# A change to a kernel

A Trainium2 kernel in Tile. Each change is traced through the code before it is run; then its result is given, and at the end why.

## The inputs

From the reference program:

~~~python
D_MODEL = 1024
BATCH = 1
SEQ = 512
DEPTH = 1
CHUNK = 64
HGRN_WIDTH = D_MODEL // 2
CONV_WIDTH = D_MODEL - HGRN_WIDTH
HGRN_EXPAND = 128
HGRN_HEADS = HGRN_WIDTH // HGRN_EXPAND
HGRN_HEAD_V = HGRN_WIDTH // HGRN_HEADS
CONV_KERNEL = 31
IN_COLS = 4 * HGRN_WIDTH + 2 * CONV_WIDTH
N_EXPERTS = 16
N_EXPERT_GROUPS = 4
EXPERTS_PER_GROUP = N_EXPERTS // N_EXPERT_GROUPS
TOP_K = 2
D_EXPERT = D_MODEL // 2
ALPHA = (2 * DEPTH) ** 0.25
BETA = (8 * DEPTH) ** -0.25
EPS = 1e-5
kernel_name = "hybrid_hgrn2_conformer_conv_grouped_moe_deepnorm"
_first_inputs = setup_inputs
_narrow_inputs = setup_inputs
~~~

The reference program's inputs, by name, type and shape:

~~~text
x: float32 [1, 512, 1024]
c: float32 [1, 1024]
ada_w: float32 [1, 1024, 6144]
ada_b: float32 [1, 6144]
w_in: float32 [1, 1024, 3072]
b_in: float32 [1, 3072]
hgrn_lb: float32 [1, 512]
hgrn_norm_w: float32 [1, 128]
conv_w: float32 [1, 31, 512]
conv_b: float32 [1, 512]
conv_ln_g: float32 [1, 512]
conv_ln_b: float32 [1, 512]
w_out: float32 [1, 1024, 1024]
b_out: float32 [1, 1024]
ln1_g: float32 [1, 1024]
ln1_b: float32 [1, 1024]
router_w: float32 [1024, 16]
router_bias: float32 [16]
w_gate: float32 [1, 16, 1024, 512]
w_up: float32 [1, 16, 1024, 512]
w_down: float32 [1, 16, 512, 1024]
ln2_g: float32 [1, 1024]
ln2_b: float32 [1, 1024]
~~~

## The kernel

This version passes the check below. Parts that the changes do not touch are left out, as marked.

~~~python
import math
from contextlib import ExitStack
from types import SimpleNamespace
import concourse.bass as bass
import concourse.tile as tile
from concourse import mybir
F32 = mybir.dt.float32
F32R = mybir.dt.float32r
F16 = mybir.dt.float16
BF16 = mybir.dt.bfloat16
I32 = mybir.dt.int32
AF = mybir.ActivationFunctionType
OP = mybir.AluOpType
AX = mybir.AxisListType
ET = mybir.EngineType
PSUM = bass.MemoryType.PSUM
# ... lines 17 to 20 left out
ALPHA = 2.0 ** 0.25
EPS = 1e-5
def bcast_rows(ap, n, parts=128):
    return bass.AP(tensor=ap.tensor, offset=ap.offset, ap=[[0, parts], [1, n]])
def router(nc, tc, K, work, psum, lg_ps):
    v, g, s = nc.vector, nc.gpsimd, nc.scalar
    sg = work.tile([128, 4, 16], F32, name="sg")
    for t in range(4):
        s.activation(sg[:, t, :], lg_ps[t], AF.Sigmoid)
    sb = work.tile([128, 4, 4, 4], F32, name="sb")
    sb16 = sb.rearrange("p t g e -> p t (g e)")
    v.tensor_tensor(sb16, sg, K.rbias[:, None, :].to_broadcast([128, 4, 16]), op=OP.add)
# ... lines 33 to 36 left out
    for d in (1, 2, 3):
        n = 4 - d
        v.tensor_tensor(cmp[:, :, :n], sbm[:, :, d:], sbm[:, :, :n], op=OP.is_gt)
        v.tensor_tensor(rank[:, :, :n], rank[:, :, :n], cmp[:, :, :n], op=OP.add)
        v.tensor_tensor(rank[:, :, d:], rank[:, :, d:], cmp[:, :, :n], op=OP.subtract)
# ... lines 42 to 46 left out
    v.tensor_reduce(gs.rearrange("p t g -> p (t g)"), tmp, axis=AX.X, op=OP.add)
    gm = work.tile([128, 4], F32, name="gm")
    v.tensor_reduce(gm, gs, axis=AX.X, op=OP.max)
    eq = work.tile([128, 4, 4], F32, name="eq")
    v.tensor_tensor(eq, gs, gm[:, :, None].to_broadcast([128, 4, 4]), op=OP.is_equal)
    v.tensor_tensor(eq, eq, K.gcode[:, None, :].to_broadcast([128, 4, 4]), op=OP.mult)
    v.tensor_reduce(gm, eq, axis=AX.X, op=OP.max)
    v.tensor_tensor(eq, eq, gm[:, :, None].to_broadcast([128, 4, 4]), op=OP.is_equal)
    v.tensor_tensor(sel, sel, eq.rearrange("p t g -> p (t g)")[:, :, None].to_broadcast([128, 16, 4]), op=OP.mult)
# ... lines 56 to 62 left out
    v.tensor_tensor(code, sel3, K.eidx[:, None, :].to_broadcast([128, 4, 16]), op=OP.mult)
    hi = work.tile([128, 4], F32, name="hi")
    v.tensor_reduce(hi, code, axis=AX.X, op=OP.max)
    sel1 = work.tile([128, 4, 16], F32, name="sel1")
    v.tensor_tensor(sel1, code, hi[:, :, None].to_broadcast([128, 4, 16]), op=OP.is_equal)
# ... lines 68 to 70 left out
    v.tensor_reduce(ws[:, 0, :], wv, axis=AX.X, op=OP.add)
    v.tensor_tensor(wv, sel1, sg, op=OP.mult)
    v.tensor_reduce(ws[:, 1, :], wv, axis=AX.X, op=OP.add)
# ... lines 74 to 76 left out
    v.tensor_tensor(ws[:, 0, :], ws[:, 0, :], ws[:, 1, :], op=OP.subtract)
# ... lines 78 to 86 left out
    v.tensor_tensor(K.cnt, cnt, K.ebase, op=OP.subtract)
    pos = work.tile([128, 4, 16], F32, name="pos")
    v.tensor_tensor(pos, car, pc[:, 0, :].rearrange("p (t e) -> p t e", t=4), op=OP.add)
    slot = work.tile([128, 2, 4], F32, name="slot")
    ps_ = work.tile([128, 4, 16], F32, name="ps_")
    v.tensor_tensor(ps_, sel3, pos, op=OP.mult)
    v.tensor_reduce(slot[:, 0, :], ps_, axis=AX.X, op=OP.add)
    v.tensor_tensor(ps_, sel1, pos, op=OP.mult)
    v.tensor_reduce(slot[:, 1, :], ps_, axis=AX.X, op=OP.add)
    v.tensor_tensor(slot[:, 0, :], slot[:, 0, :], slot[:, 1, :], op=OP.subtract)
    v.tensor_copy(K.slot, slot)
    for n, iot, dst, nc_ in ((32, K.iota32, K.dst32, 256), (64, K.iota64, K.dst64, 128)):
        parts = 128 // n
        loi = work.tile([128, 2, 4], I32, name="loi", bufs=2)
        lo = work.tile([128, 2, 4], F32, name="lo", bufs=2)
        col = work.tile([128, 2, 4], F32, name="col", bufs=2)
        v.tensor_scalar(loi, K.slot, n - 1, None, op0=OP.bitwise_and)
        v.tensor_copy(lo, loi)
        v.tensor_tensor(col, slot, lo, op=OP.subtract)
        pi = psum.tile([128, nc_], F32, name="pi")
        i = 0
        for k in range(2):
            for t in range(4):
                oh = work.tile([128, 128], F16, name="oh", bufs=3)
                v.tensor_scalar(oh, iot, lo[:, k, t:t + 1], None, op0=OP.is_equal)
                rh = work.tile([128, nc_], F16, name=f"rh{n}", bufs=3)
                v.tensor_scalar(rh, K.iotac[:, 0:256:n // 32], col[:, k, t:t + 1], K.tokc[:, k, t:t + 1],
                                op0=OP.is_equal, op1=OP.mult)
                nc.tensor.matmul(pi, oh, rh, start=i == 0, stop=i == 7)
                i += 1
        tc_ = parts / 4.0
        pad = work.tile([128, nc_], F32, name=f"pad{n}")
        v.tensor_scalar(pad, pi, 0.0, K.pad32 if n == 32 else K.pad64, op0=OP.is_equal, op1=OP.mult)
        if n == 32:
            v.scalar_tensor_tensor(dst, pi, K.qm4, pad, op0=OP.add, op1=OP.add)
            v.tensor_scalar(K.idx, dst, 2047, None, op0=OP.bitwise_and)
        else:
            half = work.tile([128, nc_], F32, name="half")
            v.tensor_scalar(half, pi, 0.5, K.hm2, op0=OP.mult, op1=OP.add)
            v.tensor_tensor(dst, half, pad, op=OP.add)
def moe_consts(nc, K, C, W):
    v, g = nc.vector, nc.gpsimd
    io = W.tile([128, 256], I32, name="io")
    g.iota(io[:, :128], pattern=[[1, 128]], base=0, channel_multiplier=-1)
    K.ident = C.tile([128, 128], F32, name="ident")
    v.tensor_scalar(K.ident, io[:, :128], 0.0, None, op0=OP.is_equal)
    K.tri = C.tile([128, 128], BF16, name="tri")
    v.tensor_scalar(K.tri, io[:, :128], 0.0, None, op0=OP.is_gt)
    K.onesb = C.tile([128, 128], BF16, name="onesb")
# ... lines 136 to 151 stand in the diff
    K.tokc = C.tile([128, 2, 4], F32, name="tokc")
    v.tensor_copy(K.tokc, io4)
    io5 = W.tile([128, 1], I32, name="io5")
    g.iota(io5, pattern=[[0, 1]], base=0, channel_multiplier=1)
    K.qm4 = C.tile([128, 1], F32, name="qm4")
    K.hm2 = C.tile([128, 1], F32, name="hm2")
    K.pad32 = C.tile([128, 1], F32, name="pad32")
    K.pad64 = C.tile([128, 1], F32, name="pad64")
    for q in range(4):
        v.memset(K.qm4[32 * q:32 * q + 32], float(q - 4))
        v.memset(K.hm2[32 * q:32 * q + 32], float(q // 2 - 2))
    v.tensor_copy(K.pad32, io5)
    v.tensor_copy(K.pad64, io5)
    v.tensor_scalar(K.pad32, K.pad32, K.qm4, 4096.0, op0=OP.subtract, op1=OP.add)
    v.tensor_scalar(K.pad64, K.pad64, K.hm2, 2048.0, op0=OP.subtract, op1=OP.add)
    K.gcode = C.tile([128, 4], F32, name="gcode")
    K.rank0 = C.tile([128, 16, 4], F32, name="rank0")
    K.eidx = C.tile([128, 16], F32, name="eidx")
    K.ebase = C.tile([128, 16], F32, name="ebase")
# ... lines 171 to 176 left out
    K.rbias = C.tile([128, 16], F32, name="rbias")
    K.wk = C.tile([128, 2, 4], F32, name="wk")
    K.slot = C.tile([128, 2, 4], I32, name="slot_i")
    K.cnt = C.tile([128, 16], I32, name="cnt_i")
    K.rexp = C.tile([128, 4], F32, name="rexp")
    v.memset(K.rexp, -0.5)
def moe_tables(K, C):
    K.idx = C.tile([128, 256], I32, name="idx_i")
    K.dst32 = C.tile([128, 256], I32, name="dst32")
    K.dst64 = C.tile([128, 128], I32, name="dst64")
    K.g2q = C.tile([128, 256], F32, name="g2q")
    K.g2h = C.tile([128, 512], F32, name="g2h")
def moe_loads(nc, K, wp, w_gate, w_up, w_down):
    def load(e):
        gu, dn = [], []
        for k in range(8):
# ... lines 193 to 195 left out
            gu.append(w)
        for f in range(4):
            w = wp.tile([128, 1024], F32, name="wt")
            nc.sync.dma_start(w, w_down[e, f * 128:(f + 1) * 128, :])
            dn.append(w)
        return gu, dn
    return load
def moe(nc, tc, K, work, psum, wload, wpre, u2d, ysd):
    v, g, s, pe = nc.vector, nc.gpsimd, nc.scalar, nc.tensor
    u2q = u2d.rearrange("t (q c) -> (t q) c", q=4)
    W = dict(wpre)
    XE = [work.tile([128, 256], F32, name=f"xe{i}", bufs=1) for i in range(4)]
    HB = [work.tile([128, 256], F32, name=f"hb{i}", bufs=1) for i in range(4)]
    def gather(e, b):
        xg = work.tile([128, 256], F32, name="xg", bufs=6) if b < 2 else XE[b % 4]
        c = e * 16 + b
        g.indirect_dma_start(out=xg, out_offset=None, in_=u2q,
                             in_offset=bass.IndirectOffsetOnAxis(ap=K.idx[:, c:c + 1], axis=0))
        return xg
    def gu(e, b, xgs, hb):
# ... lines 216 to 219 left out
        pt = psum.tile([128, 2, 4, m], F32, name="pt", bufs=2)
        for i, xg in enumerate(xgs):
            for c in range(2):
                pe.transpose(pt[:, c, :, 32 * i:32 * i + 32], xg[:, c * 128:(c + 1) * 128], K.ident)
        xT = work.tile([128, 2, 4, m], F32, name="xT", bufs=2)
        v.tensor_copy(xT, pt)
        pg = psum.tile([128, 2, cw], F32, name="pg", bufs=2)
        wgu = W[e][0]
# ... lines 228 to 232 left out
        sl = work.tile([128, cw], F32, name="sl", bufs=2)
        s.activation(sl, pg[:, 0, :], AF.Silu)
        h = HB[hb][:, :cw]
        v.tensor_tensor(h, pg[:, 1, :], sl, op=OP.mult)
        return e, b, n, hb
    def dn(e, b, n, hb):
# ... lines 239 to 242 left out
        ph = psum.tile([128, n, 128], F32, name="ph", bufs=2)
        for c in range(n):
            pe.transpose(ph[:, c, :], h[:, c * 128:(c + 1) * 128], K.ident)
        hT = work.tile([128, n, 128], F32, name="hT", bufs=2)
        v.tensor_copy(hT, ph)
        dw = 1024 // nt
        po = psum.tile([128, dw], F32, name="po", bufs=2)
        wd = W[e][1]
        for f in range(4):
            j, c = divmod(f, n)
            for q in range(nt):
                pe.matmul(po[m * q:m * q + m, :], hT[:, c, j * m:j * m + m], wd[f][:, dw * q:dw * q + dw],
                          start=f == 0, stop=f == 3)
        o = work.tile([128, dw], F32, name="o", bufs=2)
        v.tensor_tensor(o, po, K.g2q if n == 1 else K.g2h, op=OP.mult)
        dst, c = (K.dst32, e * 16 + b) if n == 1 else (K.dst64, e * 8 + b // 2)
        g.indirect_dma_start(out=ysd.rearrange("r (q c) -> (r q) c", c=dw),
                             out_offset=bass.IndirectOffsetOnAxis(ap=dst[:, c:c + 1], axis=0), in_=o, in_offset=None)
    engines = (ET.PE, ET.Activation, ET.DVE, ET.Pool)
    def extras(e, first, second):
        n_e = nc.values_load(K.cnt[0:1, e:e + 1], engines=engines, min_val=0, max_val=512)
        def level(b, prev, xgs):
            hb = next(i for i in (0, 1) if i != prev[3])
# ... lines 266 to 287 left out
    for e in range(NE):
        if e + 2 < NE:
            if e + 2 not in W:
                W[e + 2] = wload(e + 2)
# ... lines 292 to 295 left out
def layer_stats(nc, K, work, z, n, tag):
    v = nc.vector
    st = work.tile([128, n // 512, 6], F32, name=tag + "st", bufs=2)
    for i in range(n // 512):
        v.bn_stats(st[:, i, :], z[:, i * 512:(i + 1) * 512])
    mv = work.tile([128, 3], F32, name=tag + "mv", bufs=2)
    v.bn_aggr(mv[:, 0:2], st.rearrange("p a b -> p (a b)"))
    v.tensor_scalar(mv[:, 1:2], mv[:, 1:2], EPS, None, op0=OP.add)
    nc.gpsimd.tensor_tensor(mv[:, 2:3], mv[:, 1:2], K.rexp[:, 0:1], op=OP.pow)
    return mv[:, 0:1], mv[:, 2:3]
def tail(nc, tc, K, work, ysd, out):
    v, g = nc.vector, nc.gpsimd
    rows = []
    for k in range(2):
        for t in range(4):
            r = work.tile([128, 1024], F32, name=f"r{k}", bufs=2)
            nc.sync.dma_start(r, ysd[k * 512 + t * 128:k * 512 + (t + 1) * 128, :])
            rows.append(r)
    for t in range(4):
        z = K.x1a[:, t, :]
        v.scalar_tensor_tensor(z, rows[t], K.wk[:, 0, t:t + 1], z, op0=OP.mult, op1=OP.add)
    for t in range(4):
        z = K.x1a[:, t, :]
        v.scalar_tensor_tensor(z, rows[4 + t], K.wk[:, 1, t:t + 1], z, op0=OP.mult, op1=OP.add)
        mean, rstd = layer_stats(nc, K, work, z, 1024, "f")
        y = work.tile([128, 1024], F32, name="yo", bufs=2)
        v.scalar_tensor_tensor(y, z, mean, K.ln2g, op0=OP.subtract, op1=OP.mult)
        v.scalar_tensor_tensor(y, y, rstd, K.ln2b, op0=OP.mult, op1=OP.add)
        nc.sync.dma_start(out[t * 128:(t + 1) * 128, :], y)
NCH = 8
# ... lines 326 to 334 stand in the diff
    rows = W.tile([128, 128], F32, name="rows")
    v.memset(rows, 0.0)
    names = [("b_in", 24), ("conv_b", 4), ("conv_ln_g", 4), ("conv_ln_b", 4), ("c", 8)]
    r = 0
    K.c0 = {}
    for nm, n in names:
        nc.gpsimd.dma_start(rows[r:r + n, :], I[nm].rearrange("o (r c) -> (o r) c", c=128))
        K.c0[nm] = r
        r += n
    pt = psum.tile([128, 512], F32, name="ms", bufs=4)
    nc.tensor.transpose(pt[:, :128], rows, K.ident)
    K.cols = C.tile([128, 64], F32, name="cols")
    v.tensor_copy(K.cols, pt[:, :64])
    cw = W.tile([31, 512], F32, name="cw")
    nc.gpsimd.dma_start(cw, I["conv_w"][0])
    pw = psum.tile([128, 512], F32, name="ms", bufs=4)
    for m in range(4):
        nc.tensor.transpose(pw[:, m * 31:(m + 1) * 31], cw[:, m * 128:(m + 1) * 128], K.ident[:31, :31])
    K.convw = C.tile([128, 4, 31], F32, name="convw")
    v.tensor_copy(K.convw.rearrange("p m j -> p (m j)"), pw[:, :124])
    K.nbf = C.tile([128, 4], F32, name="nbf")
    v.tensor_scalar(K.nbf, K.cols[:, 4:8], -1.0, None, op0=OP.mult)
def col(K, nm, i):
    c = K.c0[nm] + i
    return K.cols[:, c:c + 1]
def mixer(nc, tc, K, I, psum, A, modd, spill, u2d):
    v, g, s, pe = nc.vector, nc.gpsimd, nc.scalar, nc.tensor
    def ms():
        return psum.tile([128, 512], F32, name="ms", bufs=4)
    def pj():
        return psum.tile([128, 512], F32, name="pj", bufs=4)
    def t2():
        return A.tile([128, 512], F32, name="t2", bufs=T2)
    def q4():
        return A.tile([128, 1024], F32, name="q4", bufs=Q4)
    def q4pair():
        a = [q4() for _ in range(2)]
        return [a[i // 2][:, (i % 2) * 512:(i % 2 + 1) * 512] for i in range(4)]
    def w4():
        return A.tile([128, 1024], F32, name="w4", bufs=W4)
    cond = A.tile([128, 8], F32, name="cond")
    cc = K.cols[:, K.c0["c"]:K.c0["c"] + 8]
    s.activation(cond, cc, AF.Sigmoid)
    v.tensor_tensor(cond, cond, cc, op=OP.mult)
    condr = A.tile([128, 8, 32], F32, name="condr")
    v.tensor_copy(condr, cond[:, :, None].to_broadcast([128, 8, 32]))
    X = K.X
    U = A.tile([128, 16, 512], F32R, name="U")
    ab = I["ada_b"]
    def ada_steps(part, pa):
        for k in range(8):
            for hf in range(2):
                w = w4()
                c0 = part * 2048 + hf * 1024
                nc.sync.dma_start(w, I["ada_w"][k * 128:(k + 1) * 128, c0:c0 + 1024])
                for jj in range(2):
                    j = hf * 2 + jj
                    pe.matmul(pa[32 * j:32 * j + 32, :], condr[:, k, :], w[:, jj * 512:(jj + 1) * 512],
                              start=k == 0, stop=k == 7)
                yield
    def ada_bias(part):
        b_ = t2()
        g.dma_start(b_, bass.AP(tensor=ab.tensor, offset=ab.offset + part * 2048, ap=[[512, 4], [0, 32], [1, 512]]))
        return b_
    x_t = I["x"].rearrange("(t p) d -> t p d", p=128)
    xns = []
    for t in range(4):
        xt = q4()
        nc.sync.dma_start(xt, x_t[t])
        xns.append(xt)
    for t in range(4):
        mean, rstd = layer_stats(nc, K, A, xns[t], 1024, "x")
        v.tensor_scalar(xns[t], xns[t], mean, rstd, op0=OP.subtract, op1=OP.mult)
    for k in range(8):
        p = pj()
        for t in range(4):
            pe.transpose(p[:, t * 128:(t + 1) * 128], xns[t][:, k * 128:(k + 1) * 128], K.ident)
        s.activation(X[:, k, :], p, AF.Copy)
    pa = ms()
    for _ in ada_steps(0, pa):
        pass
    bias1 = ada_bias(0)
    mrow = t2()
    v.tensor_tensor(mrow, pa, bias1, op=OP.add)
    pm = ms()
    for c in range(4):
        pe.transpose(pm[:, c * 128:(c + 1) * 128], mrow[:, c * 128:(c + 1) * 128], K.ident)
    mcol = A.tile([128, 4, 4], F32, name="mcol")
    v.tensor_copy(mcol, pm.rearrange("p (c j r) -> p c j r", c=4, j=4)[:, :, :, 0])
    v.tensor_scalar(mcol[:, :, 2:4], mcol[:, :, 2:4], 1.0, None, op0=OP.add)
    for k in range(8):
        sh, sc = mcol[:, k % 4, k // 4:k // 4 + 1], mcol[:, k % 4, 2 + k // 4:3 + k // 4]
# ... lines 427 to 508 stand in the diff
        v.scalar_tensor_tensor(q_[h], pq[h], col(K, "b_in", h), sgm, op0=OP.add, op1=OP.mult)
    dec = A.tile([128, 4, NCH], F32, name="dec")
    ext = A.tile([128, 4, 2, NCH], F32, name="ext")
    def decays(h):
        b = bs[h]
        bf = b.rearrange("p c i -> p (c i)")
# ... lines 515 to 555 stand in the diff
                          for x in (p, q_[h], SC[h], K.cmask4))
        for t in range(4):
            sl = slice(t * 128, (t + 1) * 128)
            pe.matmul(p5[:, t, :, 1, :], kk_[h][:, sl], q5[:, t, :, 1, :], start=True, stop=True)
            for c in range(2):
                r = t * 128 + c * 64
                pe.matmul(p[64 * c:64 * c + 32, r:r + 32], kk_[h][:, r:r + 32], q_[h][:, r:r + 32], start=True, stop=True)
        for c in range(2):
# ... lines 564 to 580 stand in the diff
            sl = slice(t * 128, (t + 1) * 128)
# ... lines 582 to 588 stand in the diff
                pu = ms()
            t, r = c // 2, (c % 2) * 64
            u_ = pu[:, (c % 4) * 128:(c % 4 + 1) * 128]
            pe.matmul(u_, kT[r:r + 64, t * 128:(t + 1) * 128], vt[t][r:r + 64, h * 128:(h + 1) * 128],
                      start=True, stop=True)
            if c == 0:
# ... lines 595 to 602 stand in the diff
            pe.matmul(p[:, sl], SC[h][:, sl], vt[t][:, h * 128:(h + 1) * 128], start=True, stop=False,
                      skip_group_check=True)
            for i in range(2):
                c = 2 * t + i
# ... lines 607 to 618 stand in the diff
                                   so[t][:, h * 128:(h + 1) * 128], op0=OP.mult, op1=OP.mult)
        return ha
    def turn(h, ha):
# ... lines 622 to 656 stand in the diff
        v.tensor_tensor(mr, pa, b_, op=OP.add)
# ... lines 658 to 684 stand in the diff
    for nm, src in (("bo", I["b_out"]), ("g1", modd[0:2, :]), ("sh2", modd[2:4, :]), ("sc2", modd[4:6, :]),
                    ("l1g", I["ln1_g"]), ("l1b", I["ln1_b"])):
        bc[nm] = q4()
        g.dma_start(bc[nm], bcast_rows(src, 1024))
    g.tensor_tensor(bc["bo"], bc["bo"], bc["g1"], op=OP.mult)
# ... lines 690 to 737 stand in the diff
            for k in range(4):
                kk = hf * 4 + k
                pe.transpose(p[:, k * 128:(k + 1) * 128], u2[:, kk * 128:(kk + 1) * 128], K.ident)
            s.activation(uT[:, hf * 4:hf * 4 + 4, :], p.rearrange("p (k j) -> p k j", k=4), AF.Copy)
        pl = ms()
# ... lines 743 to 749 stand in the diff
    with tc.If(flag > 0):
        for h in range(4):
            v.memset(SC[h], 0.0)
        for h in range(4):
            bqk = []
            for i in range(3):
                t_ = t2()
                g.dma_start(t_, spill[i, h])
                bqk.append(t_)
            b, q, k = bqk
            for lv in range(7):
                x_ = t2()
                if lv:
                    n = 1 << (lv - 1)
                    nb = 256 // n
                    bv, qv, kv, xv = (t_.rearrange("p (b u n) -> p b u n", u=2, n=n) for t_ in (b, q, k, x_))
                    mid = bv[:, :, 0, n - 1:n].to_broadcast([128, nb, n])
                    v.tensor_tensor(xv[:, :, 1, :], bv[:, :, 1, :], mid, op=OP.subtract)
                    v.tensor_tensor(xv[:, :, 0, :], mid, bv[:, :, 0, :], op=OP.subtract)
                    s.activation(x_, x_, AF.Exp)
                    v.tensor_tensor(xv[:, :, 1, :], xv[:, :, 1, :], qv[:, :, 1, :], op=OP.mult)
                    v.tensor_tensor(xv[:, :, 0, :], xv[:, :, 0, :], kv[:, :, 0, :], op=OP.mult)
                    left = right = x_
                else:
                    left, right = k, q
                p = ms()
                for t in range(4):
                    sl = slice(t * 128, (t + 1) * 128)
                    pe.matmul(p[:, sl], left[:, sl], right[:, sl], start=True, stop=True)
                v.copy_predicated(SC[h].rearrange("p (t j) -> p t j", t=4), K.lmask[:, lv, None, :].to_broadcast([128, 4, 128]),
                                  p.rearrange("p (t j) -> p t j", t=4))
def mix_consts(nc, K, C, W):
    v, g = nc.vector, nc.gpsimd
    K.smask = C.tile([128, 512], BF16, name="smask")
    v.memset(K.smask, 1.0)
    v.memset(K.smask.rearrange("p (c i) -> p c i", i=64)[:, :, 0:1], 0.0)
    st = W.tile([128, 3, 128], I32, name="st")
    g.iota(st[:, 0, :], pattern=[[0, 128]], base=0, channel_multiplier=1)
    g.iota(st[:, 1, :], pattern=[[1, 128]], base=0, channel_multiplier=0)
    v.tensor_tensor(st[:, 2, :], st[:, 0, :], st[:, 1, :], op=OP.bitwise_xor)
# ... lines 790 to 796 stand in the diff
    for lv in range(1, 7):
        v.tensor_scalar(sh, st[:, 2, :], lv - 1, None, op0=OP.logical_shift_right)
        v.scalar_tensor_tensor(K.lmask[:, lv, :], sh, 1.0, lt, op0=OP.is_equal, op1=OP.mult)
        v.tensor_tensor(K.cmask, K.cmask, K.lmask[:, lv, :], op=OP.max)
    K.cmask4 = C.tile([128, 512], mybir.dt.uint8, name="cmask4")
    v.tensor_copy(K.cmask4.rearrange("p (t j) -> p t j", t=4), K.cmask[:, None, :].to_broadcast([128, 4, 128]))
    K.bvo = C.tile([128, 2, 512], F32, name="bvo")
    K.nw = C.tile([128, 128], F32, name="nw")
    K.lg = C.tile([128, 4, 16], F32, name="lg")
def hybrid(tc, ctx, I, out):
    nc = tc.nc
    K = SimpleNamespace()
    modd = nc.dram_tensor("modd", (8, 512), F32, kind="Internal").ap()
    spill = nc.dram_tensor("spill", (3, 4, 128, 512), F32, kind="Internal").ap()
    u2d = nc.dram_tensor("u2d", (T, D), F32, kind="Internal").ap()
    ysd = nc.dram_tensor("ysd", (2 * T + 64, D), F32, kind="Internal").ap()
    C = ctx.enter_context(tc.tile_pool(name="C", bufs=1))
    K.X = C.tile([128, 8, 512], F32, name="X")
    with tc.tile_pool(name="ps", bufs=1, space=PSUM) as ps:
        with tc.tile_pool(name="W", bufs=1) as W:
            moe_consts(nc, K, C, W)
            mix_consts(nc, K, C, W)
            load_smalls(nc, K, C, W, ps, I)
        b = I["b_in"]
# ... lines 821 to 827 stand in the diff
        moe_tables(K, tb)
        nc.gpsimd.dma_start(K.g2q, bass.AP(tensor=modd.tensor, offset=modd.offset + 6 * 512, ap=[[256, 4], [0, 32], [1, 256]]))
        nc.gpsimd.dma_start(K.g2h, bass.AP(tensor=modd.tensor, offset=modd.offset + 6 * 512, ap=[[512, 2], [0, 64], [1, 512]]))
        load = moe_loads(nc, K, wp, I["w_gate"][0], I["w_up"][0], I["w_down"][0])
        pre = {0: load(0), 1: load(1)}
        with tc.tile_pool(name="rp", bufs=1, space=PSUM) as rp, tc.tile_pool(name="rw", bufs=1) as rw:
            router(nc, tc, K, rw, rp, [K.lg[:, t, :] for t in range(4)])
        with tc.tile_pool(name="mp", bufs=1, space=PSUM) as mp, tc.tile_pool(name="mw", bufs=1) as mw:
            moe(nc, tc, K, mw, mp, load, pre, u2d, ysd)
    with tc.tile_pool(name="tw", bufs=1) as tw:
        K.ln2g = tw.tile([128, D], F32, name="ln2g")
        K.ln2b = tw.tile([128, D], F32, name="ln2b")
        nc.scalar.dma_start(K.ln2g, bcast_rows(I["ln2_g"], D))
        nc.scalar.dma_start(K.ln2b, bcast_rows(I["ln2_b"], D))
        tail(nc, tc, K, tw, ysd, out)
_INS = ["x", "c", "ada_w", "ada_b", "w_in", "b_in", "hgrn_norm_w", "conv_w", "conv_b", "conv_ln_g", "conv_ln_b",
        "w_out", "b_out", "ln1_g", "ln1_b", "router_w", "router_bias", "w_gate", "w_up", "w_down", "ln2_g", "ln2_b"]
def kernel(**inputs):
    import numpy as _np
    import concourse.bacc as _bacc
    from concourse.bass_utils import run_bass_kernel_spmd as _run
    nc = _bacc.Bacc("TRN2", target_bir_lowering=False, num_devices=1)
    arrays, I = {}, {}
    for name in _INS:
        a = _np.ascontiguousarray(inputs[name])
        arrays[f"in_{name}_dram"] = a
        I[name] = nc.dram_tensor(f"in_{name}_dram", a.shape, mybir.dt.from_np(a.dtype), kind="ExternalInput").ap()
    for name in ("x", "ada_w", "w_in", "w_out"):
        I[name] = I[name][0]
    out = nc.dram_tensor("out_0_dram", (1, T, D), F32, kind="ExternalOutput").ap()
    with tile.TileContext(nc) as tc:
        with ExitStack() as ctx:
            hybrid(tc, ctx, I, out[0])
    r = _run(nc, [arrays], core_ids=[0])
    return r.results[0]["out_0_dram"]
~~~

## The check

Each version is built for the chip and then run in the instruction-level simulator with its race detector on. The run must end, and the outputs must be finite and agree with the reference within bounds. A version can fail by a data race, a semaphore race, a deadlock, NaN or inf, wrong values, a read of memory that it has not written, or a refusal by the build. The simulator fills memory that was never written with NaN and refuses most reads of bytes that still belong to an earlier tile. Tile gives a tile its slot at its first write; tiles of one tag take their slots in the order in which the code first writes them, while other ready work may be reordered; a deadlock over slots is found when the kernel is built. The race detector takes semaphore waits and drains, with what follows from them, as order. Queue order serves between TensorE's matmuls and transposes, except in the row-tile case below; on another engine it does not order a compute instruction's write after an earlier compute instruction's read, whatever the distance. It also counts as data races, when nothing orders them, two engines on one PSUM bank and 32-partition quadrant, reads included; two matmuls from different row tiles of one tiling mode into one bank and quadrant; and two Pool instructions in which different Q7 cores both read or both write the same 16 partitions, the cores being counted from each operand's start partition. A wait on an engine's compute instruction covers its earlier compute instructions. Most reads of SBUF or PSUM bytes last written under another tensor's name are refused, padding included.

## Change 1, to the kernel above

~~~diff
--- before.py
+++ after.py
@@ -136,16 +136,16 @@
     v.memset(K.onesb, 1.0)
     io2 = W.tile([128, 256], I32, name="io2")
     g.iota(io2, pattern=[[32, 256]], base=0, channel_multiplier=0)
-    K.iota256 = C.tile([128, 256], F32, name="iota256")
+    K.iota256 = C.tile([128, 256], F16, name="iota256")
     v.tensor_copy(K.iota256, io2)
     K.iotac = K.iota256
     io6 = W.tile([128, 2, 64], I32, name="io6")
     g.iota(io6, pattern=[[0, 2], [1, 64]], base=0, channel_multiplier=0)
-    K.iota64 = C.tile([128, 128], F32, name="iota64")
+    K.iota64 = C.tile([128, 128], F16, name="iota64")
     v.tensor_copy(K.iota64, io6.rearrange("p a b -> p (a b)"))
     io3 = W.tile([128, 4, 32], I32, name="io3")
     g.iota(io3, pattern=[[0, 4], [1, 32]], base=0, channel_multiplier=0)
-    K.iota32 = C.tile([128, 128], F32, name="iota32")
+    K.iota32 = C.tile([128, 128], F16, name="iota32")
     v.tensor_copy(K.iota32, io3.rearrange("p a b -> p (a b)"))
     io4 = W.tile([128, 2, 4], I32, name="io4")
     g.iota(io4, pattern=[[2048, 2], [512, 4]], base=4, channel_multiplier=4)
@@ -326,9 +326,9 @@
 Q4 = 11
 T2 = 8
 W4 = 4
-WB = 4
-NACT = 7
-CB = 3
+WB = 3
+NACT = 8
+SB = 4
 LIM = 80.0
 def load_smalls(nc, K, C, W, psum, I):
     v = nc.vector
@@ -427,82 +427,111 @@
         s.activation(U[:, k, :], X[:, k, :], AF.Identity, bias=sh, scale=sc)
         v.tensor_scalar(X[:, k, :], X[:, k, :], sc, sh, op0=OP.mult, op1=OP.add)
         v.tensor_tensor(U[:, 8 + k, :], X[:, k, :], U[:, k, :].bitcast(F32), op=OP.subtract)
-    def wstep(src, eng=None):
-        raw = w4().rearrange("p (k n) -> p k n", k=2)
-        nc.sync.dma_start(raw, src.rearrange("(k p) n -> p k n", p=128))
-        H = A.tile([128, 2, 512], F32R, name="wH", bufs=WB)
-        L = A.tile([128, 2, 512], F32R, name="wL", bufs=WB)
-        s.activation(H, raw, AF.Copy)
-        (eng or g).tensor_tensor(L, raw, H.bitcast(F32), op=OP.subtract)
-        return H, L
-    w_in = I["w_in"]
-    fill = []
-    def filler(n=1):
-        for _ in range(n):
-            while fill:
-                try:
-                    next(fill[0])
-                    break
-                except StopIteration:
-                    fill.pop(0)
-    def project(gi, channel_major):
+    w_in, w_out = I["w_in"], I["w_out"]
+    srcs = [w_in[st * 256:(st + 1) * 256, gi * 512:(gi + 1) * 512] for gi in (4, 5, 1, 0, 2, 3) for st in range(4)]
+    srcs += [w_out[st * 256:(st + 1) * 256, n * 512:(n + 1) * 512] for n in range(2) for st in range(4)]
+    raws, parts = {}, {}
+    ahead = [26]
+    def fetch(i):
+        if i < ahead[0] and i not in raws:
+            raws[i] = w4().rearrange("p (k n) -> p k n", k=2)
+            nc.sync.dma_start(raws[i], srcs[i].rearrange("(k p) n -> p k n", p=128))
+    def split(i, eng=None):
+        if i < len(srcs) and i not in parts:
+            fetch(i)
+            if i == 31:
+                H, L = (A.tile([128, 1024], F32, name="w4", bufs=W4).bitcast(F32R).rearrange("p (k n) -> p k n", k=2)
+                        for _ in range(2))
+            else:
+                H = A.tile([128, 2, 512], F32R, name="wH", bufs=WB)
+                L = A.tile([128, 2, 512], F32R, name="wL", bufs=WB)
+            s.activation(H, raws[i], AF.Copy)
+            (eng or g).tensor_tensor(L, raws[i], H.bitcast(F32), op=OP.subtract)
+            parts[i] = H, L
+    def step(i, out, channel_major):
+        split(i + 2)
+        fetch(i + 4)
+        H, L = parts[i]
+        for kk in range(2):
+            k = (i % 4) * 2 + kk
+            for m in range(4):
+                sl = slice(m * 128, (m + 1) * 128)
+                if channel_major:
+                    prods = ((H[:, kk, sl], U[:, k, :]), (H[:, kk, sl], U[:, 8 + k, :]), (L[:, kk, sl], U[:, k, :]))
+                else:
+                    prods = ((U[:, k, sl], H[:, kk, :]), (U[:, k, sl], L[:, kk, :]), (U[:, 8 + k, sl], H[:, kk, :]))
+                for j, (x, y) in enumerate(prods):
+                    pe.matmul(out[m], x, y, start=k == 0 and j == 0, stop=k == 7 and j == 2)
+    dve, act = [], []
+    def fill(nd, na):
+        for q, n in ((dve, nd), (act, na)):
+            for _ in range(min(n, len(q))):
+                q.pop(0)()
+    def project(gi, channel_major, between=None, nd=0, na=0):
         out = [pj() for _ in range(4)]
         for st in range(4):
-            H, L = wstep(w_in[st * 256:(st + 1) * 256, gi * 512:(gi + 1) * 512])
-            for kk in range(2):
-                k = st * 2 + kk
-                for m in range(4):
-                    sl = slice(m * 128, (m + 1) * 128)
-                    if channel_major:
-                        prods = ((H[:, kk, sl], U[:, k, :]), (H[:, kk, sl], U[:, 8 + k, :]), (L[:, kk, sl], U[:, k, :]))
-                    else:
-                        prods = ((U[:, k, sl], H[:, kk, :]), (U[:, k, sl], L[:, kk, :]), (U[:, 8 + k, sl], H[:, kk, :]))
-                    for i, (a, b) in enumerate(prods):
-                        pe.matmul(out[m], a, b, start=k == 0 and i == 0, stop=k == 7 and i == 2)
-            filler()
+            step(gi * 4 + st, out, channel_major)
+            if between:
+                between(st)
+            fill(nd, na)
         return out
+    for i in range(4):
+        fetch(i)
+    split(0, v)
+    split(1)
     ap_ = A.tile([128, 4, 542], F32, name="apad")
-    v.memset(ap_[:, :, 0:30], 0.0)
+    g.memset(ap_[:, :, 0:30], 0.0)
     ca = []
-    for m, p in enumerate(project(4, True)):
+    for m, p in enumerate(project(0, True)):
         t_ = A.tile([128, 512], F32, name="cv", bufs=4)
         s.activation(t_, p, AF.Identity, bias=col(K, "b_in", 16 + m))
         ca.append(t_)
-    for m, p in enumerate(project(5, True)):
+    for m, p in enumerate(project(1, True)):
         sgm = t2()
         s.activation(sgm, p, AF.Sigmoid, bias=col(K, "b_in", 20 + m))
         v.tensor_tensor(ap_[:, m, 30:542], ca[m], sgm, op=OP.mult)
     acc = [A.tile([128, 512], F32, name="cv", bufs=4) for _ in range(4)]
-    def conv(m):
-        nd = 31 - NACT
-        part = A.tile([128, 512], F32, name="cpart", bufs=2)
-        for j in range(nd, 31):
-            pr = part if j == nd else t2()
+    part = [A.tile([128, 512], F32, name="cpart", bufs=4) for _ in range(4)]
+    nd = 31 - NACT
+    def conv_act(m, j):
+        def f():
+            pr = part[m] if j == nd else t2()
             s.activation(pr, ap_[:, m, j:j + 512], AF.Copy, scale=K.convw[:, m, j:j + 1])
             if j > nd:
-                g.tensor_tensor(part, part, pr, op=OP.add)
-        v.tensor_scalar(acc[m], ap_[:, m, 0:512], K.convw[:, m, 0:1], col(K, "conv_b", m), op0=OP.mult, op1=OP.add)
-        for j in range(1, nd):
-            v.scalar_tensor_tensor(acc[m], ap_[:, m, j:j + 512], K.convw[:, m, j:j + 1], acc[m], op0=OP.mult, op1=OP.add)
-        v.tensor_tensor(acc[m], acc[m], part, op=OP.add)
+                g.tensor_tensor(part[m], part[m], pr, op=OP.add)
+        return f
+    def conv_dve(m, j):
+        def f():
+            w = K.convw[:, m, j:j + 1]
+            if j == 0:
+                v.tensor_scalar(acc[m], ap_[:, m, 0:512], w, col(K, "conv_b", m), op0=OP.mult, op1=OP.add)
+            else:
+                v.scalar_tensor_tensor(acc[m], ap_[:, m, j:j + 512], w, acc[m], op0=OP.mult, op1=OP.add)
+        return f
+    for m in range(4):
+        dve += [conv_dve(m, j) for j in range(nd)]
+        act += [conv_act(m, j) for j in range(nd, 31)]
     kk_ = q4pair()
     q_ = q4pair()
     bs = []
-    pf = project(1, True)
+    pf = project(2, True, nd=6, na=2)
     for h in range(4):
         s.activation(kk_[h], pf[h], AF.Sigmoid, bias=K.nbf[:, h:h + 1], scale=-1.0)
+    fa = []
     for h in range(4):
         a_ = t2()
         s.activation(a_, pf[h], AF.Abs, bias=col(K, "b_in", 4 + h))
-        f_ = t2()
+        f_ = A.tile([128, NCH, 64], F32, name="bb", bufs=4).rearrange("p c i -> p (c i)")
         v.tensor_scalar(f_, pf[h], col(K, "b_in", 4 + h), 0.0, op0=OP.add, op1=OP.min)
+        fa.append((a_, f_))
+    def logs(h):
+        a_, f_ = fa[h]
         s.activation(a_, a_, AF.Exp, scale=-1.0)
         s.activation(a_, a_, AF.Ln, bias=1.0)
-        v.tensor_tensor(f_, f_, a_, op=OP.subtract)
-        b = A.tile([128, NCH, 64], F32, name="bb", bufs=4)
-        v.tensor_tensor_scan(b.rearrange("p c i -> p (c i)"), K.smask, f_, 0.0, op0=OP.mult, op1=OP.add)
-        bs.append(b)
-    pq = project(0, True)
+        v.tensor_tensor(a_, f_, a_, op=OP.subtract)
+        v.tensor_tensor_scan(f_, K.smask, a_, 0.0, op0=OP.mult, op1=OP.add)
+        bs.append(f_.rearrange("p (c i) -> p c i", c=NCH))
+    pq = project(3, True, between=logs, nd=5, na=2)
     for h in range(4):
         sgm = t2()
         s.activation(sgm, pq[h], AF.Sigmoid, bias=col(K, "b_in", h))
@@ -515,41 +544,41 @@
         nc.sync.dma_start(spill[0, h], bf)
         nc.sync.dma_start(spill[1, h], q_[h])
         nc.sync.dma_start(spill[2, h], kk_[h])
-        ef = t2()
-        s.activation(ef, bf, AF.Exp)
-        v.tensor_copy(dec[:, h, :], ef.rearrange("p (c i) -> p c i", c=NCH)[:, :, 63])
-        g.tensor_tensor(X[:, h, :], q_[h], ef, op=OP.mult)
         df = t2()
         d = df.rearrange("p (c i) -> p c i", c=NCH)
         v.tensor_tensor(d, b, b[:, :, 31:32].to_broadcast([128, NCH, 64]), op=OP.subtract)
         v.tensor_copy(ext[:, h, 0, :], d[:, :, 0])
         v.tensor_scalar(ext[:, h, 1, :], d[:, :, 63], -1.0, None, op0=OP.mult)
+        ef = t2()
+        s.activation(ef, bf, AF.Exp)
+        e3 = t2()
+        s.activation(e3, df, AF.Exp)
+        s.activation(df, df, AF.Exp, scale=-1.0)
         e2f = t2()
         v.tensor_tensor(e2f.rearrange("p (c i) -> p c i", c=NCH), b[:, :, 63:64].to_broadcast([128, NCH, 64]), b,
                         op=OP.subtract)
         s.activation(e2f, e2f, AF.Exp)
+        g.tensor_tensor(X[:, h, :], q_[h], ef, op=OP.mult)
+        v.tensor_copy(dec[:, h, :], ef.rearrange("p (c i) -> p c i", c=NCH)[:, :, 63])
         g.tensor_tensor(X[:, 4 + h, :], kk_[h], e2f, op=OP.mult)
-        e3 = t2()
-        s.activation(e3, df, AF.Exp)
         v.tensor_tensor(q_[h], q_[h], e3, op=OP.mult)
-        s.activation(df, df, AF.Exp, scale=-1.0)
         v.tensor_tensor(kk_[h], kk_[h], df, op=OP.mult)
-    for h in range(4):
-        decays(h)
+    vt = q4pair()
+    pv = project(4, False, between=decays, nd=4, na=2)
+    for t, p in enumerate(pv):
+        v.tensor_tensor(vt[t], p, K.bvo[:, 0, :], op=OP.add)
     exm = A.tile([128, 1], F32, name="exm")
     v.tensor_reduce(exm, ext.rearrange("p a b c -> p (a b c)"), axis=AX.X, op=OP.max)
-    px = ms()
-    pe.transpose(px[0:1, 0:128], exm, K.ident)
     exr = A.tile([1, 1], F32, name="exr")
-    v.tensor_reduce(exr, px[0:1, 0:128], axis=AX.X, op=OP.max)
     bad = A.tile([1, 1], I32, name="bad")
-    v.tensor_scalar(bad, exr, LIM, None, op0=OP.is_gt)
-    vt = q4pair()
-    for t, p in enumerate(project(2, False)):
-        v.tensor_tensor(vt[t], p, K.bvo[:, 0, :], op=OP.add)
+    def check():
+        px = ms()
+        pe.transpose(px[0:1, 0:128], exm, K.ident)
+        v.tensor_reduce(exr, px[0:1, 0:128], axis=AX.X, op=OP.max)
+        v.tensor_scalar(bad, exr, LIM, None, op0=OP.is_gt)
     SC = q4pair()
     for h in range(4):
-        g.memset(SC[h], 0.0)
+        v.memset(SC[h], 0.0)
     def scores(h):
         p = ms()
         p5, q5, m5, c5 = (x.rearrange("p (t c u i) -> p t c u i", c=2, u=2, i=32)
@@ -564,17 +593,7 @@
             v.copy_predicated(m5[:, :, c, 1, :], c5[:, :, c, 1, :], p5[:, :, c, 1, :])
             rows = slice(64 * c, 64 * c + 32)
             v.copy_predicated(m5[rows, :, c, 0, :], c5[rows, :, c, 0, :], p5[rows, :, c, 0, :])
-    so = q4pair()
-    for t, p in enumerate(project(3, False)):
-        v.tensor_tensor(so[t], p, K.bvo[:, 1, :], op=OP.add)
-        sgm = t2()
-        s.activation(sgm, so[t], AF.Sigmoid)
-        g.tensor_tensor(so[t], so[t], sgm, op=OP.mult)
-        g.tensor_tensor(so[t].rearrange("p (h j) -> p h j", h=4), so[t].rearrange("p (h j) -> p h j", h=4),
-                        K.nw[:, None, :].to_broadcast([128, 4, 128]), op=OP.mult)
-    def put_h(i, p):
-        s.activation(U[:, i, :], p, AF.Copy)
-        v.tensor_tensor(U[:, 8 + i, :], p, U[:, i, :].bitcast(F32), op=OP.subtract)
+    SS = {}
     def states(h):
         pk = ms()
         for t in range(4):
@@ -582,7 +601,9 @@
             pe.transpose(pk[:, sl], X[:, 4 + h, sl], K.ident)
         kT = t2()
         s.activation(kT, pk, AF.Copy)
-        S = A.tile([128, 7, 128], F32, name="S", bufs=2)
+        return kT
+    def states2(h, kT):
+        S = A.tile([128, 7, 128], F32, name="S", bufs=SB)
         pu = None
         for c in range(7):
             if c % 4 == 0:
@@ -595,8 +616,29 @@
                 v.tensor_copy(S[:, 0, :], u_)
             else:
                 v.scalar_tensor_tensor(S[:, c, :], S[:, c - 1, :], dec[:, h, c:c + 1], u_, op0=OP.mult, op1=OP.add)
-        return S
-    def outputs(h, S):
+        SS[h] = S
+    kTs = {}
+    def heads(st):
+        kTs[st] = states(st)
+        scores(st)
+        if st == 0:
+            check()
+        states2(st, kTs[st])
+    po = project(5, False, between=heads, nd=1, na=2)
+    so = q4pair()
+    for t, p in enumerate(po):
+        v.tensor_tensor(so[t], p, K.bvo[:, 1, :], op=OP.add)
+        sgm = t2()
+        s.activation(sgm, so[t], AF.Sigmoid)
+        g.tensor_tensor(so[t], so[t], sgm, op=OP.mult)
+        g.tensor_tensor(so[t].rearrange("p (h j) -> p h j", h=4), so[t].rearrange("p (h j) -> p h j", h=4),
+                        K.nw[:, None, :].to_broadcast([128, 4, 128]), op=OP.mult)
+    general(nc, tc, K, A, ms, bad, spill, SC, t2)
+    def put_h(i, p):
+        s.activation(U[:, i, :], p, AF.Copy)
+        v.tensor_tensor(U[:, 8 + i, :], p, U[:, i, :].bitcast(F32), op=OP.subtract)
+    def outputs(h):
+        S = SS[h]
         p = ms()
         for t in range(4):
             sl = slice(t * 128, (t + 1) * 128)
@@ -607,12 +649,16 @@
                 if c:
                     pe.matmul(p[64 * i:64 * i + 64, sl], X[:, h, c * 64:(c + 1) * 64], S[:, c - 1, :],
                               start=False, stop=i == 1, skip_group_check=True)
+        return p
+    def rms(h, p):
         sq = t2()
         s.activation(sq, p, AF.Square)
         r_ = A.tile([128, 2, 4], F32, name="rr", bufs=2)
         v.tensor_reduce(r_[:, 0, :], sq.rearrange("p (t j) -> p t j", t=4), axis=AX.X, op=OP.add)
         v.tensor_scalar(r_[:, 0, :], r_[:, 0, :], 1.0 / 128, EPS, op0=OP.mult, op1=OP.add)
         g.tensor_tensor(r_[:, 1, :], r_[:, 0, :], K.rexp, op=OP.pow)
+        return r_
+    def gated(h, p, r_):
         ha = t2().rearrange("p (t j) -> p t j", t=4)
         for t in range(4):
             v.scalar_tensor_tensor(ha[:, t, :], p[:, t * 128:(t + 1) * 128], r_[:, 1, t:t + 1],
@@ -622,35 +668,9 @@
         pt = ms()
         for t in range(4):
             pe.transpose(pt[:, t * 128:(t + 1) * 128], ha[:, t, :], K.ident)
-        put_h(h, pt)
-    def conv_norm():
-        cn = []
-        for t in range(4):
-            p = ms()
-            for m in range(4):
-                pe.transpose(p[:, m * 128:(m + 1) * 128], acc[m][:, t * 128:(t + 1) * 128], K.ident)
-            st = A.tile([128, 6], F32, name="cst", bufs=2)
-            v.bn_stats(st, p)
-            mv = A.tile([128, 3], F32, name="cmv", bufs=2)
-            v.bn_aggr(mv[:, 0:2], st)
-            v.tensor_scalar(mv[:, 1:2], mv[:, 1:2], EPS, None, op0=OP.add)
-            g.tensor_tensor(mv[:, 2:3], mv[:, 1:2], K.rexp[:, 0:1], op=OP.pow)
-            c_ = t2()
-            v.tensor_scalar(c_, p, mv[:, 0:1], mv[:, 2:3], op0=OP.subtract, op1=OP.mult)
-            cn.append(c_)
-        for m in range(4):
-            p = ms()
-            for t in range(4):
-                pe.transpose(p[:, t * 128:(t + 1) * 128], cn[t][:, m * 128:(m + 1) * 128], K.ident)
-            ga, be = col(K, "conv_ln_g", m), col(K, "conv_ln_b", m)
-            sgm = t2()
-            s.activation(sgm, p, AF.Sigmoid, bias=be, scale=ga)
-            l_ = t2()
-            v.tensor_scalar(l_, p, ga, be, op0=OP.mult, op1=OP.add)
-            v.tensor_tensor(l_, l_, sgm, op=OP.mult)
-            put_h(4 + m, l_)
+        return pt
     def ada_rest(i):
-        pa = ms()
+        pa = pj()
         yield from ada_steps(i + 1, pa)
         b_ = ada_bias(i + 1)
         mr = t2()
@@ -658,27 +678,63 @@
         for j in range(4):
             g.dma_start(modd[i * 4 + j:i * 4 + j + 1, :], mr[32 * j:32 * j + 1, :])
         yield
+    def ada_chain():
+        for i in range(2):
+            yield from ada_rest(i)
+    adas = ada_chain()
+    def more_ada(n):
+        for _ in range(n):
+            next(adas, None)
+    ph, rh, hh = {}, {}, {}
     for h in range(4):
-        scores(h)
-    for m in range(CB):
-        conv(m)
-    general(nc, tc, K, A, ms, bad, spill, SC, t2)
-    fill += [ada_rest(0), ada_rest(1)]
-    S = {0: states(0), 1: states(1)}
-    has = {}
-    for h in range(4):
-        has[h] = outputs(h, S[h])
-        filler(4)
-        if h + 2 < 4:
-            S[h + 2] = states(h + 2)
+        ph[h] = outputs(h)
+        rh[h] = rms(h, ph[h])
+        fill(6, 3)
+        more_ada(3)
         if h:
-            turn(h - 1, has[h - 1])
-        filler(4)
-    turn(3, has[3])
-    for m in range(CB, 4):
-        conv(m)
-    filler(100)
-    conv_norm()
+            hh[h - 1] = gated(h - 1, ph[h - 1], rh[h - 1])
+            pt = turn(h - 1, hh[h - 1])
+            more_ada(2)
+            put_h(h - 1, pt)
+    hh[3] = gated(3, ph[3], rh[3])
+    more_ada(4)
+    put_h(3, turn(3, hh[3]))
+    fill(200, 200)
+    for m in range(4):
+        v.tensor_tensor(acc[m], acc[m], part[m], op=OP.add)
+    more_ada(100)
+    cn = []
+    cmv = A.tile([128, 4, 8], F32, name="cmv")
+    for t in range(4):
+        p = ms()
+        for m in range(4):
+            pe.transpose(p[:, m * 128:(m + 1) * 128], acc[m][:, t * 128:(t + 1) * 128], K.ident)
+        mv = cmv[:, t, :]
+        st = mv[:, 2:8]
+        v.bn_stats(st, p)
+        v.bn_aggr(mv[:, 0:2], st)
+        v.tensor_scalar(mv[:, 1:2], mv[:, 1:2], EPS, None, op0=OP.add)
+        g.tensor_tensor(mv[:, 2:3], mv[:, 1:2], K.rexp[:, 0:1], op=OP.pow)
+        cn.append((p, mv))
+    for t in range(4):
+        p, mv = cn[t]
+        c_ = t2()
+        v.tensor_scalar(c_, p, mv[:, 0:1], mv[:, 2:3], op0=OP.subtract, op1=OP.mult)
+        cn[t] = c_
+    ahead[0] = len(srcs)
+    fetch(26)
+    fetch(27)
+    for m in range(4):
+        p = ms()
+        for t in range(4):
+            pe.transpose(p[:, t * 128:(t + 1) * 128], cn[t][:, m * 128:(m + 1) * 128], K.ident)
+        ga, be = col(K, "conv_ln_g", m), col(K, "conv_ln_b", m)
+        sgm = t2()
+        s.activation(sgm, p, AF.Sigmoid, bias=be, scale=ga)
+        l_ = t2()
+        v.tensor_scalar(l_, p, ga, be, op0=OP.mult, op1=OP.add)
+        v.tensor_tensor(l_, l_, sgm, op=OP.mult)
+        put_h(4 + m, l_)
     xz = X.rearrange("p (t a) n -> p t (a n)", t=4)
     nc.sync.dma_start(xz, I["x"].rearrange("(t p) d -> p t d", p=128))
     bc = {}
@@ -690,48 +746,39 @@
     g.tensor_scalar(bc["sc2"], bc["sc2"], 1.0, 0.0, op0=OP.add, op1=OP.add)
     for t in range(4):
         v.scalar_tensor_tensor(xz[:, t, :], xz[:, t, :], ALPHA, bc["bo"], op0=OP.mult, op1=OP.add)
-    w_out = I["w_out"]
-    def out_mm(p, t, k, H, L):
-        sl = slice(t * 128, (t + 1) * 128)
-        for i, (a, b) in enumerate(((U[:, k, sl], H), (U[:, k, sl], L), (U[:, 8 + k, sl], H))):
-            pe.matmul(p, a, b, start=k == 0 and i == 0, stop=k == 7 and i == 2)
     def residual(t, n, p, eng):
         ns = slice(n * 512, (n + 1) * 512)
         y = t2()
         v.tensor_tensor(y, p, bc["g1"][:, ns], op=OP.mult)
         eng.tensor_tensor(xz[:, t, ns], xz[:, t, ns], y, op=OP.add)
-    p0 = [pj() for _ in range(4)]
-    for st in range(4):
-        H, L = wstep(w_out[st * 256:(st + 1) * 256, 0:512])
-        for kk in range(2):
-            for t in range(4):
-                out_mm(p0[t], t, st * 2 + kk, H[:, kk, :], L[:, kk, :])
+    rw = A.tile([128, 8, 16], F32, name="rw")
+    g.dma_start(rw, I["router_w"].rearrange("(k p) e -> p k e", p=128))
+    p0 = project(6, False)
     for t in range(4):
         residual(t, 0, p0[t], g)
-    rw = A.tile([128, 8, 16], F32, name="rw")
-    g.dma_start(rw, I["router_w"].rearrange("(k p) e -> p k e", p=128))
-    HL = [wstep(w_out[st * 256:(st + 1) * 256, 512:1024]) for st in range(4)]
-    for t in range(4):
-        p = pj()
-        for k in range(8):
-            H, L = HL[k // 2]
-            out_mm(p, t, k, H[:, k % 2, :], L[:, k % 2, :])
-        residual(t, 1, p, v)
+    split(30)
+    split(31)
+    zt = {}
+    def norm1(t):
         z = xz[:, t, :]
-        last = t == 3
         mean, rstd = layer_stats(nc, K, A, z, 1024, "z")
-        def norm(dst, src, mean, rstd, gain, shift):
-            v.scalar_tensor_tensor(dst, src, mean, gain, op0=OP.subtract, op1=OP.mult)
-            if last:
-                v.scalar_tensor_tensor(dst, dst, rstd, shift, op0=OP.mult, op1=OP.add)
-            else:
-                s.activation(dst, dst, AF.Copy, scale=rstd)
-                g.tensor_tensor(dst, dst, shift, op=OP.add)
-        norm(z, z, mean, rstd, bc["l1g"], bc["l1b"])
+        norm(t, z, z, mean, rstd, bc["l1g"], bc["l1b"])
+    def norm(t, dst, src, mean, rstd, gain, shift):
+        v.scalar_tensor_tensor(dst, src, mean, gain, op0=OP.subtract, op1=OP.mult)
+        if t >= 2:
+            v.scalar_tensor_tensor(dst, dst, rstd, shift, op0=OP.mult, op1=OP.add)
+        else:
+            s.activation(dst, dst, AF.Copy, scale=rstd)
+            g.tensor_tensor(dst, dst, shift, op=OP.add)
+    def norm2(t):
+        z = xz[:, t, :]
         mean, rstd = layer_stats(nc, K, A, z, 1024, "z")
         u2 = q4()
-        norm(u2, z, mean, rstd, bc["sc2"], bc["sh2"])
+        norm(t, u2, z, mean, rstd, bc["sc2"], bc["sh2"])
         nc.sync.dma_start(u2d[t * 128:(t + 1) * 128, :], u2)
+        zt[t] = u2
+    def logits(t):
+        u2 = zt[t]
         uT = q4().rearrange("p (k j) -> p k j", k=8)
         for hf in range(2):
             p = ms()
@@ -743,7 +790,24 @@
         for k in range(8):
             pe.matmul(pl[:, :16], uT[:, k, :], rw[:, k, :], start=k == 0, stop=k == 7)
         v.tensor_copy(K.lg[:, t, :], pl[:, :16])
-        s.activation(z, z, AF.Copy, scale=ALPHA)
+        s.activation(xz[:, t, :], xz[:, t, :], AF.Copy, scale=ALPHA)
+    for t in range(4):
+        p = pj()
+        sl = slice(t * 128, (t + 1) * 128)
+        for k in range(8):
+            H, L = parts[28 + k // 2]
+            for j, (x, y) in enumerate(((U[:, k, sl], H[:, k % 2, :]), (U[:, k, sl], L[:, k % 2, :]),
+                                        (U[:, 8 + k, sl], H[:, k % 2, :]))):
+                pe.matmul(p, x, y, start=k == 0 and j == 0, stop=k == 7 and j == 2)
+        residual(t, 1, p, v)
+        norm1(t)
+        if t >= 1:
+            norm2(t - 1)
+        if t >= 2:
+            logits(t - 2)
+    norm2(3)
+    logits(2)
+    logits(3)
 def general(nc, tc, K, A, ms, bad, spill, SC, t2):
     v, g, s, pe = nc.vector, nc.gpsimd, nc.scalar, nc.tensor
     flag = nc.values_load(bad[0:1, 0:1], engines=(ET.PE, ET.Activation, ET.DVE, ET.Pool), min_val=0, max_val=1)
@@ -790,7 +854,7 @@
     lt = W.tile([128, 128], F32, name="lt")
     v.tensor_tensor(lt, st[:, 0, :], st[:, 1, :], op=OP.is_lt)
     K.lmask = C.tile([128, 7, 128], mybir.dt.uint8, name="lmask")
-    K.cmask = C.tile([128, 128], mybir.dt.uint8, name="cmask")
+    K.cmask = W.tile([128, 128], mybir.dt.uint8, name="cmask")
     sh = W.tile([128, 128], I32, name="sh")
     v.tensor_scalar(K.lmask[:, 0, :], st[:, 2, :], 0.0, None, op0=OP.is_equal)
     v.tensor_copy(K.cmask, K.lmask[:, 0, :])
@@ -821,7 +885,7 @@
         nc.gpsimd.dma_start(K.bvo, bass.AP(tensor=b.tensor, offset=b.offset + 1024, ap=[[0, 128], [512, 2], [1, 512]]))
         nc.gpsimd.dma_start(K.nw, bcast_rows(I["hgrn_norm_w"], 128))
         nc.gpsimd.dma_start(K.rbias, bcast_rows(I["router_bias"], 16))
-        with tc.tile_pool(name="A", bufs=1) as A:
+        with tc.tile_pool(name="A", bufs=1) as A, tc.manual_schedule():
             mixer(nc, tc, K, I, ps, A, modd, spill, u2d)
     K.x1a = K.X.rearrange("p (t a) n -> p t (a n)", t=4)
     with tc.tile_pool(name="tb", bufs=1) as tb, tc.tile_pool(name="wp", bufs=36) as wp:
~~~

### Trace

1. Inventory, in diff order.
- `K.iota256`, `K.iota64`, `K.iota32` become F16. Constants become WB=3, NACT=8, SB=4.
- `wstep` and `filler` become `fetch`/`split`/`step`/`fill` (tags `w4`, `wH`, `wL`). `project` takes an index into `srcs` and a `between` hook.
- `g.memset` fills the head of `apad`. The convolution becomes closures, with `cpart` at 4 buffers. `bb` now holds `f_`, and `logs` is deferred.
- `decays` is reordered and runs inside project(4). `check` is deferred. SC is cleared by VectorE.
- `heads` runs inside project(5) with S at 4 buffers. `general` moves after it. `outputs`/`rms`/`gated`/`turn` are split, and ada takes its bank from `pj`.
- The convolution norm holds four `ms` tiles and one `cmv`. The output projection, norms and logits are pipelined. `cmask` moves to W, and `tc.manual_schedule()` is added.

2. Does F16 lose iota values? `iota256` holds 32*i, at most 8160 = 255*32, and eight significant bits fit F16. The other two stop at 63 and 31. The VectorE page of the Trainium skill says compute is FP32 internally, so `is_equal` against the F32 scalars `lo` and `col` stays exact.

3. Are the projection indices right? `srcs` follows (4,5,1,0,2,3), so project(0) and project(1) are the convolution halves, 2 is f, 3 is q, 4 is v and 5 is the gate. Each use has its old bias and orientation. project(6) reads parts 24 to 27, w_out columns 0 to 511. The final loop reads `parts[28 + k // 2]`, columns 512 to 1023. All agree.

4. Can `wH`/`wL` with three slots jam? Before step(0), parts 0 and 1 exist. step(0) splits 2, and step(1) splits 3 into the slot of part 0, whose matmuls are already listed. A middle trip, step(10), splits 12 over part 9, consumed in step(9). step(23) splits 25 over 22. step(27) splits 29 over 26. `split(30)` takes the slot of 27, leaving 28, 29, 30. No later read blocks a slot.

5. Can `w4` jam? `fetch(4)` in step(0) reuses raw 0, read by split(0). With `ahead` 26, the last early fetch is 25 and its split is in step(23), so ada gets all four slots. Afterwards 26 and 27 are fetched, then 28 to 31 during steps 24 to 27. At `split(31)`, raws 28 to 30 have been split and raw 31 occupies one slot, so H and L take two of the three free ones. Both are fully written through F32R bitcasts before the matmuls: H by ScalarE, L by Pool, all operands in SBUF.

6. Space is near the limit, so it is summed in bytes with 32-byte rounding. A: U 32768, q4 45056, t2 16384, w4 16384, wH+wL 24576, apad 8672, cv 8192, cpart 8192, bb 8192, S 14336, total 182752. Small A tiles: cond 32, condr 1024, mcol 64, dec 128, ext 256, exm/exr/bad 96, rr 64, cmv 128, x and z statistics 384, rw 512, total 2688. A is 185440.

7. C: X 16384; ident, tri, onesb 1024; iotas 1024; tokc 32; four columns 128; gcode 32; rank0 256; eidx, ebase, rbias 192; wk, slot, cnt, rexp 160; cols 256; convw 512; nbf 32; smask 1024; lmask 896; cmask4 512; bvo 4096; nw 512; lg 256, giving 27328. The total is 212768. The SBUF page of the Trainium skill gives about 208 KiB usable, 212992. It fits narrowly; lines 171-176 are left out.

8. Does `t2` (8 slots) run out? Four `a_` tiles stay live from project(2) to `logs(h)`. Each trip of project(3) adds at most two short-lived `pr`: peak near six. `decays` has `df`, `ef`, `e3`, `e2f`, then `pr`. In the convolution norm four `c_` plus `sgm` and `l_` make six. `general` starts with no `t2` tile having a later reader and needs b, q, k, x_. All fit.

9. PSUM tags. Each project uses four `pj`, evacuated before the next. ada's `pa` comes after `so` has read project(5). In the head loop the `ms` order is ph0, ph1, pt0, ph2, pt1, ph3, pt2, pt3. `ph3` needs a fourth bank after gated(0), gated(1) and the put_h calls have freed theirs. The norm loop holds exactly four `ms`, after `put_h(3, ...)`; the transposes in the `m` loop follow the `c_` reads. No cycle.

10. Row tiles: `states2` multiplies `kT[r:r + 64]` with r 0 then 64 into one `pu` bank. Is that a TensorE race? After matmul c, VectorE reads `u_` (`tensor_copy` or `scalar_tensor_tensor`), and Tile serializes any same-bank pair of two engines within a tensor. Matmul c+1 therefore waits for a read that waited for matmul c. The wait chain survives the move.

11. Convolution counts: dve has 4*23 = 92 entries and act 4*8 = 32. The projects drain 24+20+16+4 = 64 and 8*4 = 32. The head loop takes 24 more, and `fill(200, 200)` the last 4. `part[m]` is first written at j=23 and `acc[m]` at j=0. `acc` shares `cv` with `ca`, last read in project(1). All 31 taps land before `acc + part`.

12. Decay data: `f_` holds min(x,0), `a_` becomes `f_` minus the log, and the scan writes `f_` from `a_`, with the same values as before. `e3` reads `df` before the in-place negative Exp. `ext` is complete after decays(3), before `exm`. `bad` is written in heads(0), before the `values_load`. `general` runs after all four `scores` and before `outputs` reads SC, so exact scores still override.

13. `cmv`: `st = mv[:, 2:8]` overlaps the Pool pow output `mv[:, 2:3]`. `bn_aggr` reads `st` first; the pow input `mv[:, 1:2]` comes from a later VectorE write. A wait on that write covers `bn_aggr`, and Tile tracks the tile as well.

14. ada has 17 yields per part, 34 in all. The head loop takes 22 and `more_ada(100)` the rest, so all eight `modd` rows are written before the `bc` loads. `condr` remains in A.

15. Tail: `q4` holds six `bc` tiles, up to two u2 and one or two uT, at most ten of 11. For t=3 the order is norm1(3), norm2(2), logits(1), then norm2(3), logits(2), logits(3). The ALPHA scaling of a row always follows its norm2. `put_h` rewrites U only after project(5). X is reloaded after the last `outputs`.

16. `cmask` in W is read only to build `cmask4` and inside `mix_consts`, before W closes. `manual_schedule` keeps the written order, and steps 4, 5, 8 and 9 show every slot freed earlier in that order.

17. No fault was met. The riskiest new accesses are part 31 through `w4`, closed by raws 28 to 30 being split first, and the narrow space margin. The forecast is a pass, with residual doubt over space and `manual_schedule` around `tc.If`.

Verdict before the run: it passes the check (chance of passing: 80 in 100).

### Result

The version passed the check.

## Why change 1 passed

A near version deadlocked:

~~~text
DeadlockException: Deadlock detected!
Tile cmv_2383 (needed by I-2384, InstBNStatsAggregate from kernel.py::714) is waiting for a slot of tag 'cmv' (without tag= or offset=, a tile's tag is its name) of pool 'A' (bufs=2); all of that tag's slots are held by cmv_2361, cmv_2372.
Tile w4_2547 (needed by I-2548, InstDMACopy from kernel.py::438) is waiting for a slot of tag 'w4' (without tag= or offset=, a tile's tag is its name) of pool 'A' (bufs=4); all of that tag's slots are held by w4_2406, w4_2408, w4_2487, w4_2517.
If the tiles on a line above must be live at the same time, raise bufs= for their tag or give some of them another tag.
  line 921, in kernel: with tile.TileContext(nc) as tc:
~~~

From that version to this one:

~~~diff
--- before.py
+++ after.py
@@ -705,11 +705,12 @@
     more_ada(100)
     cn = []
+    cmv = A.tile([128, 4, 8], F32, name="cmv")
     for t in range(4):
         p = ms()
         for m in range(4):
             pe.transpose(p[:, m * 128:(m + 1) * 128], acc[m][:, t * 128:(t + 1) * 128], K.ident)
-        st = A.tile([128, 6], F32, name="cst", bufs=2)
+        mv = cmv[:, t, :]
+        st = mv[:, 2:8]
         v.bn_stats(st, p)
-        mv = A.tile([128, 3], F32, name="cmv", bufs=2)
         v.bn_aggr(mv[:, 0:2], st)
         v.tensor_scalar(mv[:, 1:2], mv[:, 1:2], EPS, None, op0=OP.add)
~~~

The easiest place to break is the two-pass convolution norm. The first `for t in range(4)` loop stores `cn.append((p, mv))`. Only the second loop reads the mean and the `pow` result, in `v.tensor_scalar(c_, p, mv[:, 0:1], mv[:, 2:3], ...)`. All four `mv` are therefore live together.

This version allocates once, `cmv = A.tile([128, 4, 8], F32, name="cmv")`, and takes `mv = cmv[:, t, :]` with `st = mv[:, 2:8]`. No trip needs a further slot. The `pow` result overwrites the first element of `st` only after `v.bn_aggr` has read it.

The near version allocated `mv` in each trip with `bufs=2`. Trips 0 and 1 took both slots, and the third `bn_aggr` needed another. The readers that would free one come later in the written order. The message names this: `cmv_2383`, needed by `InstBNStatsAggregate`, with `cmv_2361` and `cmv_2372` holding the tag. The rule comes from the message: tiles live together need that many slots.

The message's `w4` line is likely a consequence, since the differing lines do not touch `w4`.

The kernel before change 1 also had `bufs=2` for `cmv`. There `c_` was computed in the same trip as `mv`, so each slot was free again in time.

On a chip. No chip run of this version is shown, and a pass in the simulator leaves that open.

The trace in hindsight. The forecast was right, but the deciding count, four live `cmv` against the slots, appears in no step. Step 13 checked only the overlap inside the tile. Step 9 counted the four `ms` of the same loop.

False steps:
- Step 16, "steps 4, 5, 8 and 9 show every slot freed": they count `wH`/`wL`, `w4`, `t2`, `pj` and `ms`; `cmv`, `rr` and `S` are not counted.
- Step 14, "The head loop takes 22": the loop takes 18, and `more_ada(4)` after it takes 4.
- Step 9, "`ph3` needs a fourth bank": only `ph2` is still live then, so `ph3` is the second live tile.

Step 7 rested on left-out lines 171-176. The pass settles the space doubt and the `manual_schedule` doubt for build and simulator.

To carry over. When a loop is split so that per-trip tiles are read only in a second loop, count the live tiles of every tag the first loop allocates, small statistics included, against `bufs`, or check that one tile holds all the rows.
